# Host-side packing of the weight matrices into per-block contiguous layout, with a two-part channel re-layout transfer and a new interleave of the recurrence with the convolution branch

A Trainium2 kernel in raw Bass for eight cores, reviewed for correctness before it was run.

## The reference

~~~python
import jax, jax.numpy as jnp
from jax import lax
import numpy as np
D_MODEL = 1024
BATCH = 8
SEQ = 2048
DEPTH = 2
CHUNK = 64
PLE_DIM = 256
EPS = 1e-6
HG_HEADS = 4
HG_DK = 128
HG_DV = 128
HG_WIDTH = HG_HEADS * HG_DK
CONV_WIDTH = 512
CONV_K = 31
D_FF = 2816
FFN_CONV_K = 3
COL_Q = HG_WIDTH
COL_F = HG_WIDTH
COL_I = HG_HEADS * HG_DV
COL_OG = HG_HEADS * HG_DV
COL_GLU = 2 * CONV_WIDTH
COL_GATE = 2 * D_MODEL
SPLITS = tuple(int(v) for v in np.cumsum([COL_Q, COL_F, COL_I, COL_OG, COL_GLU, D_MODEL]))
IN_COLS = COL_Q + COL_F + COL_I + COL_OG + COL_GLU + COL_GATE
kernel_name = "hybrid_hgrn2_conformer_convffn_ple"
def rmsnorm(x, g):
    xf = x.astype(jnp.float32)
    y = xf * lax.rsqrt(jnp.mean(xf * xf, axis=-1, keepdims=True) + EPS)
    return (y * g.astype(jnp.float32)).astype(x.dtype)
def layernorm(x, g, b):
    xf = x.astype(jnp.float32)
    mu = jnp.mean(xf, axis=-1, keepdims=True)
    var = jnp.mean(jnp.square(xf - mu), axis=-1, keepdims=True)
    y = (xf - mu) * lax.rsqrt(var + EPS)
    return (y * g.astype(jnp.float32) + b.astype(jnp.float32)).astype(x.dtype)
def causal_dwconv(x, w, b):
    k, c = w.shape
    y = lax.conv_general_dilated(
        x, w[:, None, :].astype(x.dtype), window_strides=(1,), padding=[(k - 1, 0)],
        dimension_numbers=("NWC", "WIO", "NWC"), feature_group_count=c)
    return y + b.astype(x.dtype)
def hgrn2_recurrence(q, k, v, log_f):
    bsz, seq, h, dk = q.shape
    dv = v.shape[-1]
    nc = seq // CHUNK
    def to_chunks(t):
        return t.astype(jnp.float32).reshape(bsz, nc, CHUNK, h, t.shape[-1]).transpose(1, 0, 3, 2, 4)
    qc, kc, vc, gc = to_chunks(q), to_chunks(k), to_chunks(v), to_chunks(log_f)
    mask = jnp.tril(jnp.ones((CHUNK, CHUNK), dtype=bool))[:, :, None]
    def step(state, inp):
        qb, kb, vb, gb = inp
        cum = jnp.cumsum(gb, axis=-2)
        o_inter = jnp.einsum("bhtk,bhkv->bhtv", qb * jnp.exp(cum), state)
        diff = cum[:, :, :, None, :] - cum[:, :, None, :, :]
        decay = jnp.exp(jnp.where(mask, diff, -jnp.inf))
        scores = jnp.einsum("bhtk,bhsk,bhtsk->bhts", qb, kb, decay)
        o_intra = jnp.einsum("bhts,bhsv->bhtv", scores, vb)
        last = cum[:, :, -1:, :]
        new_state = (jnp.exp(last[:, :, 0, :])[..., None] * state
                     + jnp.einsum("bhsk,bhsv->bhkv", kb * jnp.exp(last - cum), vb))
        return new_state, o_inter + o_intra
    s0 = jnp.zeros((bsz, h, dk, dv), jnp.float32)
    _, out = lax.scan(step, s0, (qc, kc, vc, gc))
    return out.transpose(1, 0, 3, 2, 4).reshape(bsz, seq, h, dv)
def setup_inputs(seed: int = 0) -> dict:
    key = jax.random.key(seed)
    ks = iter(jax.random.split(key, 32))
    nrm = lambda shape, scale: jax.random.normal(next(ks), shape, jnp.float32) * scale
    gain = lambda shape: 1.0 + nrm(shape, 0.01)
    return {
        "x": nrm((BATCH, SEQ, D_MODEL), 1.0),
        "p": nrm((DEPTH, BATCH, SEQ, PLE_DIM), 1.0),
        "g_mix": gain((DEPTH, D_MODEL)),
        "w_in": nrm((DEPTH, D_MODEL, IN_COLS), D_MODEL ** -0.5),
        "hg_lb_logits": nrm((DEPTH, HG_WIDTH), 0.5),
        "hg_norm_g": gain((DEPTH, HG_DV)),
        "w_br_a": nrm((DEPTH, HG_HEADS * HG_DV, D_MODEL), (HG_HEADS * HG_DV) ** -0.5),
        "b_glu": nrm((DEPTH, COL_GLU), 0.01),
        "conv_w": nrm((DEPTH, CONV_K, CONV_WIDTH), CONV_K ** -0.5),
        "conv_b": nrm((DEPTH, CONV_WIDTH), 0.01),
        "ln_g": gain((DEPTH, CONV_WIDTH)),
        "ln_b": nrm((DEPTH, CONV_WIDTH), 0.01),
        "w_br_b": nrm((DEPTH, CONV_WIDTH, D_MODEL), CONV_WIDTH ** -0.5),
        "w_out": nrm((DEPTH, D_MODEL, D_MODEL), D_MODEL ** -0.5),
        "g_ffn": gain((DEPTH, D_MODEL)),
        "w_up": nrm((DEPTH, D_MODEL, 2 * D_FF), D_MODEL ** -0.5),
        "ffn_conv_w": nrm((DEPTH, FFN_CONV_K, 2 * D_FF), FFN_CONV_K ** -0.5),
        "ffn_conv_b": nrm((DEPTH, 2 * D_FF), 0.01),
        "w_down": nrm((DEPTH, D_FF, D_MODEL), D_FF ** -0.5),
        "g_ple": gain((DEPTH, D_MODEL)),
        "w_ple_gate": nrm((DEPTH, D_MODEL, D_MODEL), D_MODEL ** -0.5),
        "w_ple_proj": nrm((DEPTH, PLE_DIM, D_MODEL), PLE_DIM ** -0.5),
        "g_final": gain((D_MODEL,)),
    }
def reference(x, p, g_mix, w_in, hg_lb_logits, hg_norm_g, w_br_a, b_glu, conv_w, conv_b,
              ln_g, ln_b, w_br_b, w_out, g_ffn, w_up, ffn_conv_w, ffn_conv_b, w_down,
              g_ple, w_ple_gate, w_ple_proj, g_final):
    bsz, seq, _ = x.shape
    lb_all = jnp.cumsum(jax.nn.softmax(hg_lb_logits.astype(jnp.float32), axis=0), axis=0)
    lb_all = lb_all - lb_all[0:1]
    for i in range(DEPTH):
        h = rmsnorm(x, g_mix[i])
        proj = h @ w_in[i]
        zq, zf, zi, zog, zglu, zga, zgb = jnp.split(proj, SPLITS, axis=-1)
        lb = lb_all[i]
        log_f = jnp.logaddexp(jnp.log(lb), jnp.log1p(-lb) + jax.nn.log_sigmoid(zf.astype(jnp.float32)))
        k_in = -jnp.expm1(log_f)
        q = jax.nn.silu(zq.astype(jnp.float32))
        o = hgrn2_recurrence(q.reshape(bsz, seq, HG_HEADS, HG_DK),
                             k_in.reshape(bsz, seq, HG_HEADS, HG_DK),
                             zi.reshape(bsz, seq, HG_HEADS, HG_DV),
                             log_f.reshape(bsz, seq, HG_HEADS, HG_DK))
        o = rmsnorm(o, hg_norm_g[i]).reshape(bsz, seq, HG_HEADS * HG_DV)
        o = (o * jax.nn.silu(zog.astype(jnp.float32))).astype(x.dtype)
        y_a = o @ w_br_a[i]
        u = zglu + b_glu[i]
        u = u[..., :CONV_WIDTH] * jax.nn.sigmoid(u[..., CONV_WIDTH:])
        u = causal_dwconv(u, conv_w[i], conv_b[i])
        u = jax.nn.silu(layernorm(u, ln_g[i], ln_b[i]))
        y_b = u @ w_br_b[i]
        y = jax.nn.sigmoid(zga) * y_a + jax.nn.sigmoid(zgb) * y_b
        x = x + y @ w_out[i]
        hf = rmsnorm(x, g_ffn[i])
        up = causal_dwconv(hf @ w_up[i], ffn_conv_w[i], ffn_conv_b[i])
        x = x + (jax.nn.silu(up[..., :D_FF]) * up[..., D_FF:]) @ w_down[i]
        gate = jax.nn.sigmoid(rmsnorm(x, g_ple[i]) @ w_ple_gate[i])
        x = x + gate * (p[i] @ w_ple_proj[i])
    return rmsnorm(x, g_final)
~~~

## The kernel before

This version passed the check below.

Parts that the change does not touch are left out, as marked.

~~~python
from contextlib import ExitStack
import numpy as np
import concourse.bass as bass
import concourse.mybir as mybir
from concourse.bass_utils import run_bass_kernel_spmd
F32 = mybir.dt.float32
BF16 = mybir.dt.bfloat16
AF = mybir.ActivationFunctionType
ALU = mybir.AluOpType
D = 1024
SEQ = 2048
T = 1024
NHALF = 2
DEPTH = 2
EPS = 1e-6
DFF = 2816
PH = 4
NG = 16
NLAG = 9
TAU = T // PH
HALO = NLAG - 1
NCOL = 280
C_GMIX, C_GFFN, C_GPLE, C_GFIN, C_HGN, C_BGLU, C_CB, C_LNG, C_LNB, C_FW, C_FB, C_LG0, C_LG1 = (
    0, 8, 16, 24, 32, 33, 41, 57, 73, 89, 221, 265, 269)
NCONST = 128 + 128 + 512 + 32 + 128
ARENA = 77824
NSLOT = 5
class Tl:
    __slots__ = ("ap", "w", "r", "dsem", "dcnt", "name", "dead")
    def __init__(self, ap, name=""):
        self.ap = ap
        self.w = None
# ... lines 33 to 37 left out
class Bank:
    __slots__ = ("ap", "parts")
    def __init__(self, ap, parts):
        self.ap = ap
        self.parts = parts
# ... lines 43 to 49 left out
class Prog:
    ENG = ("pe", "act", "dve", "pool", "sp")
    def __init__(self, nc, es):
# ... lines 53 to 56 left out
        self.sem = {e: es.enter_context(nc.semaphore("s_" + e)) for e in self.ENG}
        self.seen = {e: {} for e in self.ENG}
        self.nsem = 0
    def new_sem(self):
        self.nsem += 1
        return self.es.enter_context(self.nc.semaphore("d%d" % self.nsem))
    def _wait(self, eng, deps):
        for k, v in deps.items():
# ... lines 65 to 67 left out
            sem = self.sem[k] if isinstance(k, str) else k
            self.q[eng].append(lambda e, sem=sem, v=v: e.wait_ge(sem, v))
    def _deps(self, eng, reads, writes):
        deps = {}
# ... lines 72 to 86 left out
        return deps
    def op(self, eng, fn, reads=(), writes=(), inc=True):
        self._wait(eng, self._deps(eng, reads, writes))
        if inc:
            self.cnt[eng] += 1
            c = self.cnt[eng]
            sem = self.sem[eng]
            self.q[eng].append(lambda e, fn=fn, sem=sem: fn(e).then_inc(sem, 1))
        else:
            c = self.cnt[eng] + 1
# ... lines 97 to 100 left out
        for t in _flat(writes):
            t.w = (eng, c)
            t.r = {}
    def dma(self, eng, fn, out_t=None, in_t=None, sem_t=None):
        reads = [in_t] if in_t is not None else []
        writes = [out_t] if out_t is not None else []
        self._wait(eng, self._deps(eng, reads, writes))
        st = out_t if out_t is not None else sem_t
        if st.dsem is None:
            st.dsem = self.new_sem()
        st.dcnt += 16
        sem, v = st.dsem, st.dcnt
        self.q[eng].append(lambda e, fn=fn, sem=sem: fn(e).then_inc(sem, 16))
        if out_t is not None:
            out_t.w = (sem, v)
            out_t.r = {}
        if in_t is not None:
            in_t.r[sem] = v
    def dmas(self, fns, out_t, ins=()):
        for eng in sorted({e for e, _ in fns}):
            self._wait(eng, self._deps(eng, ins, [out_t]))
        if out_t.dsem is None:
            out_t.dsem = self.new_sem()
        sem = out_t.dsem
        for eng, fn in fns:
            out_t.dcnt += 16
            self.q[eng].append(lambda e, fn=fn, sem=sem: fn(e).then_inc(sem, 16))
        out_t.w = (sem, out_t.dcnt)
        out_t.r = {}
        for t in _flat(ins):
            t.r[sem] = out_t.dcnt
    def run(self, block):
# ... lines 133 to 146 left out
        def _(e):
            for f in q["pool"]:
                f(e)
        @block.sync
        def _(e):
            for f in q["sp"]:
                f(e)
def build_nc(n_layers=DEPTH):
    nc = bass.Bass("TRN2", target_bir_lowering=False)
    dr = {}
    def din(name, shape):
        dr[name] = nc.dram_tensor(name, list(shape), F32, kind="ExternalInput").ap()
        return dr[name]
    xT = din("xT", [D, SEQ])
    pT = din("pT", [DEPTH, 256, SEQ])
    cvec_d = din("cvec", [DEPTH, 128, NCOL])
    const_d = din("consts", [128, NCONST])
    cwv_d = din("cwv", [DEPTH, 128, NG * NLAG * PH])
    w_in = din("w_in", [DEPTH, D, 5120])
    w_br_a = din("w_br_a", [DEPTH, 512, D])
    w_br_b = din("w_br_b", [DEPTH, 512, D])
    w_out = din("w_out", [DEPTH, D, D])
    w_up = din("w_up", [DEPTH, D, 2 * DFF])
    w_down = din("w_down", [DEPTH, DFF, D])
    w_pg = din("w_ple_gate", [DEPTH, D, D])
    w_pp = din("w_ple_proj", [DEPTH, 256, D])
    scr_u = [nc.dram_tensor("scr_u%d" % i, [128, T], BF16, kind="Internal").ap() for i in range(4)]
    scr_dg = [[nc.dram_tensor("scr_dg%d_%d" % (l, g), [128, NLAG * 128], BF16, kind="Internal").ap() for g in range(NG)]
              for l in range(DEPTH)]
    scr_n = nc.dram_tensor("scr_n", [4, 128, T], BF16, kind="Internal").ap()
    scr_rs = [nc.dram_tensor("scr_rs%d" % i, [1, T], F32, kind="Internal").ap() for i in range(NHALF)]
    outT = nc.dram_tensor("outT", [D, SEQ], F32, kind="ExternalOutput").ap()
    with ExitStack() as es:
        x_sb = es.enter_context(nc.sbuf_tensor("x_sb", [128, 8, SEQ], F32))
        h_sb = es.enter_context(nc.sbuf_tensor("h_sb", [128, 8, T], BF16))
        ws_sb = es.enter_context(nc.sbuf_tensor("ws_sb", [128, NSLOT, 4096], BF16))
        ar = es.enter_context(nc.sbuf_tensor("arena", [128, ARENA // 2], BF16))
        cv_sb = es.enter_context(nc.sbuf_tensor("cv_sb", [128, DEPTH, NCOL], F32))
        ident_sb = es.enter_context(nc.sbuf_tensor("ident", [128, 128], BF16))
        ones_sb = es.enter_context(nc.sbuf_tensor("ones", [128, 128], BF16))
        mask_sb = es.enter_context(nc.sbuf_tensor("mask", [128, 128], F32))
        smask_sb = es.enter_context(nc.sbuf_tensor("smask", [128, 512], F32))
        S32_sb = es.enter_context(nc.sbuf_tensor("S32", [128, 512], F32))
        uhalo_sb = es.enter_context(nc.sbuf_tensor("uhalo", [128, NG, HALO], BF16))
        cwv_sb = es.enter_context(nc.sbuf_tensor("cwv_sb", [128, DEPTH, NG, NLAG * PH], BF16))
        i32_sb = es.enter_context(nc.sbuf_tensor("i32", [128, 32], BF16))
        ones4_sb = es.enter_context(nc.sbuf_tensor("ones4", [128, 128], BF16))
        stash_sb = es.enter_context(nc.sbuf_tensor("stash", [128, 44, 2], BF16))
        lb_sb = es.enter_context(nc.sbuf_tensor("lb", [128, 4, 4], F32))
        lbc_sb = es.enter_context(nc.sbuf_tensor("lbc", [128, 2, 4], F32))
        hsm_sb = es.enter_context(nc.sbuf_tensor("hsm", [128, 3, 32], F32))
        lbs_sb = es.enter_context(nc.sbuf_tensor("lbs", [128, 2, 2, 4], F32))
        pss = [es.enter_context(nc.psum_tensor("ps%d" % i, [128, 1024], F32)) for i in range(4)]
        P = Prog(nc, es)
# ... lines 201 to 205 left out
        slots = [Tl(ws_sb[:, i, :], "slot%d" % i) for i in range(NSLOT)]
        cv = [Tl(cv_sb[:, l, :], "cv%d" % l) for l in range(DEPTH)]
        ident = Tl(ident_sb[:], "ident")
        ones = Tl(ones_sb[:], "ones")
# ... lines 210 to 214 left out
        su_t = [Tl(scr_u[i], "scr_u%d" % i) for i in range(4)]
        dg_t = [[Tl(scr_dg[l][g], "scr_dg%d_%d" % (l, g)) for g in range(NG)] for l in range(DEPTH)]
        sn_t = [Tl(scr_n[i], "scr_n%d" % i) for i in range(4)]
        cwv = [Tl(cwv_sb[:, l], "cwv%d" % l) for l in range(DEPTH)]
        i32 = Tl(i32_sb[:], "i32")
        ones4 = Tl(ones4_sb[:], "ones4")
# ... lines 221 to 242 left out
        named = {}
        def AR(off, nbytes, dtype=BF16, name=""):
            assert off % 4 == 0 and nbytes % 4 == 0 and off + nbytes <= ARENA, (name, off, nbytes)
            v = ar[:, off // 2:(off + nbytes) // 2]
# ... lines 247 to 254 left out
            for (o, e_, old) in live:
                if o < off + nbytes and off < e_:
# ... lines 257 to 264 left out
                    if o < off:
                        keep.append((o, off, old))
                    if off + nbytes < e_:
                        keep.append((off + nbytes, e_, old))
                else:
                    keep.append((o, e_, old))
            live[:] = keep
            live.append((off, off + nbytes, t))
            return t
        def mm(out_t, out_ap, l_t, l_ap, r_t, r_ap, start, stop, inc):
# ... lines 275 to 302 left out
        wstate = {"emitted": 0, "released": -1}
        def wadd(fns):
            blocks.append(fns)
            return len(blocks) - 1
        def w_emit_upto(n):
            while wstate["emitted"] < min(n + 1, len(blocks)):
                i = wstate["emitted"]
                st = slots[i % NSLOT]
                P.dmas([("pool", lambda e, fn=fn, st=st: fn(e, st.ap)) for fn in blocks[i]], st)
                wstate["emitted"] += 1
        def wtile(i):
            assert i < wstate["emitted"], (i, wstate)
            assert i > wstate["released"]
            return slots[i % NSLOT]
        def wrel(i):
            assert i == wstate["released"] + 1, (i, wstate)
            wstate["released"] = i
            w_emit_upto(i + NSLOT)
        def blk_k(src, l, k, c0, ncol):
            def fn(e, sap):
                return e.dma_start(out=sap[:, 0:k * ncol].rearrange("p (k n) -> p k n", k=k),
                                   in_=src[l, :, c0:c0 + ncol].rearrange("(k p) n -> p k n", p=128))
            return fn
        def blk_br(l, c0):
            def fa(e, sap):
                return e.dma_start(out=sap[:, 0:2048].rearrange("p (k n) -> p k n", k=4),
                                   in_=w_br_a[l, :, c0:c0 + 512].rearrange("(k p) n -> p k n", p=128))
            def fb(e, sap):
                return e.dma_start(out=sap[:, 2048:4096].rearrange("p (k n) -> p k n", k=4),
                                   in_=w_br_b[l, :, c0:c0 + 512].rearrange("(k p) n -> p k n", p=128))
            return [fa, fb]
        def blk_wd(l, kh, c0):
            def fn(e, sap):
                return e.dma_start(out=sap[:, 0:2816].rearrange("p (k n) -> p k n", k=11),
                                   in_=w_down[l, kh * 1408:(kh + 1) * 1408, c0:c0 + 256].rearrange("(k p) n -> p k n", p=128))
            return fn
        def plan_pass(l, stages, vfirst):
            W = {}
            if "mix" in stages:
                order = (("f", 1), ("q", 0), ("v", 2), ("og", 3), ("glub", 5), ("glua", 4))
                if vfirst:
                    order = (order[2],) + order[:2] + order[3:]
                for nm, b in order:
                    W[nm] = wadd([blk_k(w_in, l, 8, b * 512, 512)])
                W["ga0"] = wadd([blk_k(w_in, l, 8, 3072, 512)])
                W["gb0"] = wadd([blk_k(w_in, l, 8, 4096, 512)])
                W["br0"] = wadd(blk_br(l, 0))
                W["ga1"] = wadd([blk_k(w_in, l, 8, 3584, 512)])
                W["br1"] = wadd(blk_br(l, 512))
                W["gb1"] = wadd([blk_k(w_in, l, 8, 4608, 512)])
                for ob in range(2):
                    W["wo%d" % ob] = wadd([blk_k(w_out, l, 8, ob * 512, 512)])
            if "ffn" in stages:
                for g in range(6):
                    nco = 512 if g < 5 else 256
                    W["ug%d" % g] = wadd([blk_k(w_up, l, 8, g * 512, nco)])
                    W["uv%d" % g] = wadd([blk_k(w_up, l, 8, DFF + g * 512, nco)])
                for cb in range(4):
                    W["wd%d_0" % cb] = wadd([blk_wd(l, 0, cb * 256)])
                    W["wd%d_1" % cb] = wadd([blk_wd(l, 1, cb * 256)])
            if "ple" in stages:
                for ob in range(2):
                    W["pg%d" % ob] = wadd([blk_k(w_pg, l, 8, ob * 512, 512)])
                    W["pp%d" % ob] = wadd([blk_k(w_pp, l, 2, ob * 512, 512)])
            return W
        plans = {}
        for l in range(n_layers):
            for stage in ("mix", "ffn", "ple"):
                for hf in range(NHALF):
                    plans[(l, stage, hf)] = plan_pass(l, [stage], l == 0 and hf == 0)
        P.dma("sp", lambda e: e.dma_start(out=cv[0].ap, in_=cvec_d[0, :, :]), out_t=cv[0])
        def load_x(hf, t_):
            c0 = hf * T + t_ * 512
            for kc in range(8):
                P.dma("sp", lambda e, kc=kc: e.dma_start(out=xt[kc][hf][t_].ap, in_=xT[kc * 128:(kc + 1) * 128, c0:c0 + 512]),
                      out_t=xt[kc][hf][t_])
        pcs = {}
        sidx = {"v": 0, "f": 1, "q": 2, "og": 3}
        def load_piece(nm, hd):
            st = slots[sidx[nm]]
            b = {"f": 1, "q": 0, "v": 2, "og": 3}[nm]
            c0, n = (b * 512, 512) if nm == "v" else (b * 512 + hd * 128, 128)
            o0 = 0 if nm == "v" else hd * 128
            t = pcs[nm, hd] = Tl(None, "piece_%s%d" % (nm, hd))
            P.dma("pool", lambda e: e.dma_start(out=st.ap.rearrange("p (k n) -> p k n", k=8)[:, :, o0:o0 + n],
                                                in_=w_in[0, :, c0:c0 + n].rearrange("(k p) n -> p k n", p=128)), out_t=t)
        def landed(t):
            return {t.dsem: t.dcnt}
        load_x(0, 0)
        P._wait("pool", landed(xt[3][0][0]))
        for hd in range(2):
            for nm in ("f", "q", "og"):
                load_piece(nm, hd)
        P._wait("sp", landed(pcs["q", 1]))
        load_x(0, 1)
        P._wait("pool", landed(xt[3][0][1]))
        for nm in ("f", "q", "og"):
            load_piece(nm, 2)
        P.dma("pool", lambda e: e.dma_start(out=ident.ap, in_=const_d[:, 0:128]), out_t=ident)
        load_piece("v", 0)
        for nm in ("f", "q", "og"):
            load_piece(nm, 3)
        P.dma("sp", lambda e: e.dma_start(out=mask.ap, in_=const_d[:, 128:256]), out_t=mask)
        P.dma("sp", lambda e: e.dma_start(out=cv[1].ap, in_=cvec_d[1, :, :]), out_t=cv[1])
        wstate["emitted"] = 4
        mset(smask, smask.ap, 1.0)
# ... lines 409 to 424 left out
        NSCR = 65536
        def norm_steps(l, hf, gcol, dst, act_only):
            nsq = [AR(NSCR + i * 1024, 1024, BF16, "nsq%d" % i) for i in range(8)]
            nrs = [AR(NSCR + 8192 + i * 2048, 2048, F32, "nrs%d" % i) for i in range(2)]
# ... lines 429 to 440 left out
            def root(t_):
                act(nrs[t_], nrs[t_].ap, ss[t_], ss[t_].ap, AF.Ln, bias=EPS, scale=1.0 / D)
                act(nrs[t_], nrs[t_].ap, nrs[t_], nrs[t_].ap, AF.Exp, scale=-0.5)
            def scaled(t_, k0):
                for kc in range(k0, k0 + 4):
                    stt(dst[kc][t_], dst[kc][t_].ap, xt[kc][hf][t_], xt[kc][hf][t_].ap, cv[l].ap[:, gcol + kc:gcol + kc + 1],
                        nrs[t_], nrs[t_].ap, ALU.mult, ALU.mult, rd=[cv[l]])
            squares(0)
# ... lines 449 to 468 left out
        class Acc:
            def __init__(self, hf, base=NSCR, rsb=NSCR + 4096, lag=3, late=False, direct=False):
                self.hf, self.rsb, self.lag, self.late, self.direct = hf, rsb, lag, late, direct
                self.sq = [AR(base + i * 2048, 2048, BF16, "asq%d" % i) for i in range(lag + 1)]
# ... lines 473 to 494 left out
            def finish(self):
# ... lines 496 to 501 left out
                if not self.direct:
                    d_ = rs_t[self.hf]
                    P.dma("sp", lambda e: e.dma_start(out=d_.ap, in_=rs.ap[0:1, :]), out_t=d_, in_t=rs)
        def load_rs(hf):
            rs2 = AR(NSCR + 8192, 4096, F32, "rs2")
            d_ = rs_t[hf]
            P.dma("sp", lambda e: e.dma_start(out=rs2.ap, in_=d_.ap.to_broadcast([128, T])), out_t=rs2, in_t=d_)
            return rs2
        def scale_steps(l, hf, gcol, dst, acc=None):
            rs2 = load_rs(hf) if acc is None else acc[0].rs
            yield
            n = 0
            for i in range(6):
                for _ in range(3 if i < 4 else 2):
                    t_, kc = n // 8, n % 8
                    n += 1
                    stt(dst[kc][t_], dst[kc][t_].ap, xt[kc][hf][t_], xt[kc][hf][t_].ap, cv[l].ap[:, gcol + kc:gcol + kc + 1],
                        rs2, rs2.ap[:, t_ * 512:(t_ + 1) * 512], ALU.mult, ALU.mult, rd=[cv[l]])
                yield
        st_sq = [AR(8192 + i * 1024, 1024, BF16, "ssq%d" % i) for i in range(4)]
        st_rs = [AR(12288 + i * 2048, 2048, F32, "srs%d" % i) for i in range(2)]
        def start_norm(t_):
            b = ps()
            for kc in range(8):
                q_, xk = st_sq[kc % 4], xt[kc][0][t_]
                if kc % 2 == 0:
                    act(q_, q_.ap, xk, xk.ap, AF.Square)
                else:
                    tt(q_, q_.ap, xk, xk.ap, xk, xk.ap, ALU.mult)
                mm(b, b.ap, ones, ones.ap, q_, q_.ap, kc == 0, kc == 7, True)
            r_ = st_rs[t_]
            act(r_, r_.ap, b, b.ap, AF.Ln, bias=EPS, scale=1.0 / D)
# ... lines 534 to 545 left out
            tt(d, d.ap.rearrange("p (m c) -> p m c", c=32), i32, i32.ap.unsqueeze(1).to_broadcast([128, NLAG * PH, 32]),
               cwv[l], cwv[l].ap[:, g, :].unsqueeze(2).to_broadcast([128, NLAG * PH, 32]), ALU.mult, eng=eng)
        def taps_ahead(l, side):
            ring_ = [AR(53280 + i * 2304, 2304, BF16, "tap%d" % i) for i in range(4)]
            for g in range(NG):
                if g % 2 == 0:
                    next(side, None)
                d = ring_[g % 4]
                build_taps(l, g, d, "dve")
                P.dma("sp", lambda e, d=d, g=g: e.dma_start(out=dg_t[l][g].ap, in_=d.ap), out_t=dg_t[l][g], in_t=d)
                if g % 2 == 1:
                    yield
        def kview(st, k, ncol):
            return st.ap[:, 0:k * ncol].rearrange("p (k n) -> p k n", k=k)
        def mixer(l, hf, W):
            cvl = cv[l]
            set_banks(range(8), range(4))
            wf, wq = wtile(W["f"]), wtile(W["q"])
            wfv, wqv = kview(wf, 8, 512), kview(wq, 8, 512)
            wv, wg = wtile(W["v"]), wtile(W["og"])
            wvv, wgv = kview(wv, 8, 512), kview(wg, 8, 512)
            early = l == 0 and hf == 0
            def gate_mm(hd, t_, which):
                hs = slice(hd * 128, (hd + 1) * 128)
                p_ = ps()
                w_, wv_ = {"f": (wf, wfv), "q": (wq, wqv), "og": (wg, wgv), "v": (wv, wvv)}[which]
                if early:
                    w_ = Bank(None, (w_, pcs[which, 0 if which == "v" else hd]))
                for kc in range(8):
                    x_ = h[kc][t_]
                    if which == "v":
                        mm(p_, p_.ap, x_, x_.ap[:, hs], w_, wv_[:, kc, :], kc == 0, kc == 7, kc == 7)
                    else:
                        mm(p_, p_.ap, w_, wv_[:, kc, hs], x_, x_.ap, kc == 0, kc == 7, kc == 7)
                return p_
            first = [{}, {}]
            if not early:
                for hd, nm in ((0, "f"), (0, "q"), (0, None), (0, "v"), (1, "f"), (1, "q"), (1, "v"), (0, "og"), (1, "og")):
                    if nm is None:
                        flush()
                    else:
                        first[hd][nm] = gate_mm(hd, 0, nm)
            sog = [AR(c * 1024, 1024, BF16, "sog%d" % c) for c in range(8)]
            sogv = ar[:, 0:4096].rearrange("p (c h t) -> p c h t", c=8, h=4)
            CB = 16384
            QT = [AR(CB + c * 3072, 1024, BF16, "QT%d" % c) for c in range(8)]
            KT = [AR(CB + c * 3072 + 1024, 1024, BF16, "KT%d" % c) for c in range(8)]
# ... lines 593 to 607 left out
            def tset(hd, t_):
                return tmp[t_ if early and hd >= 2 else hd % 2]
            def gate_og(hd, t_, pz):
                cs = slice(t_ * 4, (t_ + 1) * 4)
# ... lines 612 to 769 left out
            UW = TAU + HALO
            uP = [AR(57344 + cc * 4 * UW * 2, 4 * UW * 2, BF16, "uP%d" % cc) for cc in range(4)]
            uPv = [t.ap.rearrange("p (q t) -> p q t", q=4) for t in uP]
            NDG = 4
# ... lines 774 to 791 left out
            def fill_steps():
# ... lines 793 to 798 left out
                for cc in range(4):
                    usv = us[cc % 2].ap.rearrange("p (f t) -> p f t", f=PH)
                    for t_ in range(2):
# ... lines 802 to 806 left out
                        sg = sgt[t_]
                        act(sg, sg.ap, pg, pg.ap, AF.Sigmoid, bias=cvl.ap[:, C_BGLU + 4 + cc:C_BGLU + 5 + cc], rd=[cvl])
                        yield
                        pa = ps()
# ... lines 811 to 820 left out
                for g2 in range(NG // 2):
# ... lines 822 to 825 left out
                    for j in range(2):
                        g = 2 * g2 + j
                        q_ = g % 4
                        d = dgP[g % NDG]
                        for m in range(NLAG):
                            mm(pc, pc.ap[:, j * TAU:(j + 1) * TAU], d, d.ap[:, m * 128:(m + 1) * 128],
                               uP[cc], uPv[cc][:, q_, HALO - m:HALO - m + TAU], m == 0, m == NLAG - 1, m == NLAG - 1)
                    for j in range(2):
                        g = 2 * g2 + j
                        q_ = g % 4
                        act(uc32[cc], uc32[cc].ap[:, q_ * TAU:(q_ + 1) * TAU], pc, pc.ap[:, j * TAU:(j + 1) * TAU], AF.Identity,
                            bias=cvl.ap[:, C_CB + g:C_CB + g + 1], rd=[cvl])
                        if g + NDG < NG:
# ... lines 839 to 848 left out
                for cc in range(4):
                    for src_, dst_ in ((ucb[cc], p1), (sqb[cc], p2)):
                        for q_ in range(4):
                            mm(dst_, dst_.ap[:, 0:TAU], ones4, ones4.ap, src_, src_.ap[:, q_ * TAU:(q_ + 1) * TAU],
                               cc == 0 and q_ == 0, cc == 3 and q_ == 3, q_ == 3)
                    yield
                P._wait("pool", {"pe": P.cnt["pe"]})
                wrel(W["glub"])
                mt, vt = AR(65792, 1024, F32, "mt"), AR(66816, 1024, F32, "vt")
                act(mt, mt.ap, p1, p1.ap[:, 0:TAU], AF.Identity, scale=1.0 / 512)
                tt(vt, vt.ap, mt, mt.ap, mt, mt.ap, ALU.mult)
                stt(vt, vt.ap, p2, p2.ap[:, 0:TAU], 1.0 / 512, vt, vt.ap, ALU.mult, ALU.subtract)
                act(vt, vt.ap, vt, vt.ap, AF.Ln, bias=EPS)
                act(vt, vt.ap, vt, vt.ap, AF.Exp, scale=-0.5)
                lnst["mt"], lnst["vt"] = mt, vt
            n_side = 29 if early else 28
            n_main = 28
            lead, tail = (4, 0) if early else (5, 1)
            done = 0
            for i, _ in enumerate(fill_steps()):
                while done < n_side and done * (n_main - lead - tail) < (i + 1 - lead) * n_side:
                    next(rec, None)
                    done += 1
            for _ in rec:
                pass
            un = [AR(57344 + cc * 2112, 2048, BF16, "un%d" % cc) for cc in range(4)]
            ucs = AR(8192, 8192, BF16, "ucs")
            def ln_dve(cc):
                mt, vt = lnst["mt"], lnst["vt"]
                v3 = uc32[cc].ap.rearrange("p (q t) -> p q t", q=4)
                tt(uc32[cc], v3, uc32[cc], v3, mt, mt.ap.unsqueeze(1).to_broadcast([128, 4, TAU]), ALU.subtract)
                tt(uc32[cc], v3, uc32[cc], v3, vt, vt.ap.unsqueeze(1).to_broadcast([128, 4, TAU]), ALU.mult)
            def ln_act(cc):
                v3 = uc32[cc].ap.rearrange("p (q t) -> p q t", q=4)
                for q_ in range(4):
                    g = 4 * cc + q_
                    act(un[cc], un[cc].ap[:, q_ * TAU:(q_ + 1) * TAU], uc32[cc], v3[:, q_, :], AF.Silu,
                        bias=cvl.ap[:, C_LNB + g:C_LNB + g + 1], scale=cvl.ap[:, C_LNG + g:C_LNG + g + 1], rd=[cvl])
                P.dma("sp", lambda e: e.dma_start(out=sn_t[cc].ap, in_=un[cc].ap), out_t=sn_t[cc], in_t=un[cc])
            def to_channels():
                src = scr_n.rearrange("k (f c) (q t) -> q c k f t", f=PH, q=4)
                dst = ar[:, 4096:8192].rearrange("p (k f t) -> p k f t", k=4, f=PH)
                P.dmas([("sp", lambda e, q_=q_: e.dma_start(out=dst[32 * q_:32 * q_ + 32], in_=src[q_])) for q_ in range(4)], ucs, sn_t)
            set_banks(range(8), range(4))
            t1s = [AR(32768 + i * 4096, 4096, F32, "t1_%d" % i) for i in range(4)]
            sig = [AR(49152 + i * 4096, 4096, F32, "sig%d" % i) for i in range(2)]
            nsig = [0]
            def branch_a(ob, oi):
                wga, wbr = wtile(W["ga%d" % ob]), wtile(W["br%d" % ob])
                gav = kview(wga, 8, 512)
                brav = wbr.ap[:, 0:2048].rearrange("p (k n) -> p k n", k=4)
                os_ = slice(oi * 128, (oi + 1) * 128)
                pA, pC = ps2(), ps2()
                for t_ in range(2):
                    sl = slice(t_ * 512, (t_ + 1) * 512)
# ... lines 904 to 913 left out
                stt(t1s[oi], t1s[oi].ap, s_, s_.ap, 1.0, pC, pC.ap, ALU.add, ALU.mult)
            def branch_b(ob, oi):
                wgb, wbr = wtile(W["gb%d" % ob]), wtile(W["br%d" % ob])
                gbv = kview(wgb, 8, 512)
                brbv = wbr.ap[:, 2048:4096].rearrange("p (k n) -> p k n", k=4)
                os_ = slice(oi * 128, (oi + 1) * 128)
                oc = ob * 4 + oi
                pB, pD = ps2(), ps2()
                for t_ in range(2):
# ... lines 923 to 925 left out
                for t_ in range(2):
                    sl = slice(t_ * 512, (t_ + 1) * 512)
                    for kc in range(4):
                        mm(pD, pD.ap[:, sl], wbr, brbv[:, kc, os_], ucs, ucs.ap[:, kc * T + t_ * 512:kc * T + (t_ + 1) * 512], kc == 0, kc == 3, kc == 3)
                s_ = sig[nsig[0] % 2]
                nsig[0] += 1
                act(s_, s_.ap, pB, pB.ap, AF.Tanh, scale=0.5)
                stt(s_, s_.ap.rearrange("p (t f) -> p t f", f=PH), s_, s_.ap.rearrange("p (t f) -> p t f", f=PH), 1.0,
                    pD, pD.ap.rearrange("p (f t) -> p t f", f=PH), ALU.add, ALU.mult)
                if y[oc] is None:
                    y[oc] = AR(16384 + oc * 2048, 2048, BF16, "y%d" % oc)
                tt(y[oc], y[oc].ap, t1s[oi], t1s[oi].ap, s_, s_.ap, ALU.add)
            y = [None] * 8
            ln_dve(0)
            ln_dve(1)
            branch_a(0, 0)
            ln_act(0)
            ln_dve(2)
            ln_dve(3)
            ln_act(1)
            branch_a(0, 1)
            ln_act(2)
            ln_act(3)
            to_channels()
            P._wait("pool", landed(ucs))
            wrel(W["glua"])
            branch_a(0, 2)
            branch_a(0, 3)
            for oi in range(4):
                branch_b(0, oi)
            wrel(W["ga0"])
            wrel(W["gb0"])
            wrel(W["br0"])
            for oi in range(4):
                branch_a(1, oi)
                branch_b(1, oi)
            wrel(W["ga1"])
            wrel(W["br1"])
            wrel(W["gb1"])
            npair = 2 if l == 0 and hf == 0 else 3
            set_banks((4, 5), range(npair))
            acc = Acc(hf, 57344, 61440) if l == 0 and hf == 0 else Acc(hf)
            pend.append(acc.finish)
            for ob in range(2):
                wo = wtile(W["wo%d" % ob])
                wov = kview(wo, 8, 512)
                pos = [None] * 4
                def wo_mm(oi, ks):
# ... lines 974 to 976 left out
                    for t_ in range(2):
                        sl = slice(t_ * 512, (t_ + 1) * 512)
                        for kc in ks:
                            mm(po, po.ap[:, sl], wo, wov[:, kc, oi * 128:(oi + 1) * 128], y[kc], y[kc].ap[:, sl], kc == 0, kc == 7, kc == 7)
                nfirst = npair if ob == 0 else 0
                for oi in range(nfirst):
                    wo_mm(oi, range(6))
                for oi in range(4):
                    oc = ob * 4 + oi
                    wo_mm(oi, range(6, 8) if oi < nfirst else range(8))
                    po = pos[oi]
                    stt(xs[oc][hf], xs[oc][hf].ap, po, po.ap, 0.5, xs[oc][hf], xs[oc][hf].ap, ALU.mult, ALU.add)
                    acc.step(oc)
                    yield
                wrel(W["wo%d" % ob])
        def ple_in(l, hf):
            pbt = AR(45056 + hf * 4096, 4096, BF16, "pb%d" % hf)
            pbv = pbt.ap.rearrange("p (k n) -> p k n", k=2)
            P.dma("pool", lambda e: e.dma_start(out=pbv, in_=pT[l, :, hf * T:(hf + 1) * T].rearrange("(k p) n -> p k n", p=128)), out_t=pbt)
            return pbt, pbv
        def ffn(l, hf, W, pb):
            cvl = cv[l]
            set_banks(range(8), range(4))
            def up_mm(g, ji, gv):
                nj = 4 if g < 5 else 2
                wt_ = wtile(W[("ug%d", "uv%d")[gv] % g])
                wvw = kview(wt_, 8, 128 * nj)
                pz = ps2()
                for t_ in range(2):
# ... lines 1006 to 1012 left out
            ZW = 1028
# ... lines 1014 to 1100 left out
        def ple(l, hf, W, h, pbt, pbv):
# ... lines 1102 to 1118 left out
            tp2 = [AR(8192 + i * 4096, 4096, F32, "ptp%d" % i) for i in range(2)]
            def gated(oc, pg, pp):
                sg, tp = sg2[oc % 2], tp2[oc % 2]
                if oc == 0 and hf == 0:
# ... lines 1123 to 1145 left out
        class Side:
            def __init__(self, cls, key):
                self.cls, self.key = cls, key
            def __getitem__(self, i):
                return self.cls[self.key]
        def ple_last(l, W, h, pbt, pbv):
# ... lines 1152 to 1159 left out
            rst = [AR(69632 + i * 2048, 2048, F32, "lrs%d" % i) for i in range(2)]
            def blk(n):
                t_, oc = n // 8, n % 8
                os_ = slice(oc % 4 * 128, (oc % 4 + 1) * 128)
# ... lines 1164 to 1230 left out
        start_norm(0)
        P._wait("sp", landed(pcs["og", 3]))
        load_x(1, 0)
        load_x(1, 1)
# ... lines 1235 to 1239 left out
        for l in range(n_layers):
# ... lines 1241 to 1252 left out
            else:
                ple_last(l, plans[(l, "ple", 1)], hp, *pb[1])
        P._wait("sp", {t.dsem: t.dcnt for t in out_tiles})
        P.run(block)
    return nc
def _cvec(inp):
    cv = np.zeros((DEPTH, 128, NCOL), np.float32)
    f = lambda a: np.asarray(a, np.float32)
    for l in range(DEPTH):
        cv[l, :, C_GMIX:C_GMIX + 8] = f(inp["g_mix"])[l].reshape(8, 128).T
        cv[l, :, C_GFFN:C_GFFN + 8] = f(inp["g_ffn"])[l].reshape(8, 128).T
        cv[l, :, C_GPLE:C_GPLE + 8] = f(inp["g_ple"])[l].reshape(8, 128).T
        cv[l, :, C_GFIN:C_GFIN + 8] = f(inp["g_final"]).reshape(8, 128).T
        cv[l, :, C_HGN] = f(inp["hg_norm_g"])[l]
        cv[l, :, C_BGLU:C_BGLU + 8] = f(inp["b_glu"])[l].reshape(8, 128).T
        for col, name in ((C_CB, "conv_b"), (C_LNG, "ln_g"), (C_LNB, "ln_b")):
            cv[l, :, col:col + NG] = np.tile(f(inp[name])[l].reshape(NG, 32).T, (PH, 1))
        cv[l, :, C_FW:C_FW + 132] = f(inp["ffn_conv_w"])[l].reshape(3, 44, 128).transpose(2, 1, 0).reshape(128, 132)
        cv[l, :, C_FB:C_FB + 44] = f(inp["ffn_conv_b"])[l].reshape(44, 128).T
        cv[l, :, C_LG0:C_LG0 + 4] = f(inp["hg_lb_logits"])[0].reshape(4, 128).T
        cv[l, :, C_LG1:C_LG1 + 4] = f(inp["hg_lb_logits"])[1].reshape(4, 128).T
    return cv
def _cwv(inp):
    w = np.asarray(inp["conv_w"], np.float32)
    out = np.zeros((DEPTH, PH, 32, NG, NLAG, PH), np.float32)
    for m in range(NLAG):
        for a in range(PH):
            for b in range(PH):
                d = PH * m + b - a
                if 0 <= d <= 30:
                    out[:, a, :, :, m, b] = w[:, 30 - d, :].reshape(DEPTH, NG, 32).transpose(0, 2, 1)
    return out.reshape(DEPTH, 128, NG * NLAG * PH)
def _consts():
    c = np.zeros((128, NCONST), np.float32)
    c[:, 0:128] = np.eye(128, dtype=np.float32)
    s = np.arange(128)[:, None]
    t = np.arange(128)[None, :]
    c[:, 128:256] = (t >= s).astype(np.float32)
    sm = np.ones((128, 512), np.float32)
    sm[:, 0::128] = 0.0
    c[:, 256:768] = sm
    c[:, 768:800] = np.tile(np.eye(32, dtype=np.float32), (PH, 1))
    c[:, 800:928] = np.kron(np.eye(PH, dtype=np.float32), np.ones((32, 32), np.float32))
    return c
_NC_CACHE = {}
def kernel(**inputs):
    inp = {k: np.asarray(v) for k, v in inputs.items()}
    key = DEPTH
    if key not in _NC_CACHE:
        _NC_CACHE[key] = build_nc(DEPTH)
    nc = _NC_CACHE[key]
    x = np.asarray(inp["x"], np.float32)
    p = np.asarray(inp["p"], np.float32)
    cvec = _cvec(inp)
    consts = _consts()
    cwv = _cwv(inp)
    shared = {k: np.ascontiguousarray(inp[k], dtype=np.float32) for k in
              ("w_in", "w_br_a", "w_br_b", "w_out", "w_up", "w_down", "w_ple_gate", "w_ple_proj")}
    in_maps = []
    for b in range(8):
        m = dict(shared)
        m["xT"] = np.ascontiguousarray(x[b].T)
        m["pT"] = np.ascontiguousarray(p[:, b].transpose(0, 2, 1))
        m["cvec"] = cvec
        m["consts"] = consts
        m["cwv"] = cwv
        in_maps.append(m)
    res = run_bass_kernel_spmd(nc, in_maps, core_ids=list(range(8)))
    out = np.stack([np.ascontiguousarray(res.results[b]["outT"].T) for b in range(8)], axis=0)
    return out.astype(np.float32)
~~~

## The change

The weights are rearranged on the host so that each weight block is already a [128, n] image of its SBUF slot, and each block load becomes one DMA with long contiguous rows. The f, q and og blocks are packed head by head, so that the first pass can still load them in per-head pieces, and `HeadMajor` gives the matmuls the matching view. `to_channels` is split into two halves so that the first two channel groups move while the last two are still being normalised. The `lead` and `tail` values are retuned so that the recurrence finishes a little earlier beside the convolution branch.

~~~diff
--- before.py
+++ after.py
@@ -161,16 +161,15 @@
     pT = din("pT", [DEPTH, 256, SEQ])
     cvec_d = din("cvec", [DEPTH, 128, NCOL])
     const_d = din("consts", [128, NCONST])
     cwv_d = din("cwv", [DEPTH, 128, NG * NLAG * PH])
-    w_in = din("w_in", [DEPTH, D, 5120])
-    w_br_a = din("w_br_a", [DEPTH, 512, D])
-    w_br_b = din("w_br_b", [DEPTH, 512, D])
-    w_out = din("w_out", [DEPTH, D, D])
-    w_up = din("w_up", [DEPTH, D, 2 * DFF])
-    w_down = din("w_down", [DEPTH, DFF, D])
-    w_pg = din("w_ple_gate", [DEPTH, D, D])
-    w_pp = din("w_ple_proj", [DEPTH, 256, D])
+    w_in = din("w_in", [DEPTH, 10, 128, 4096])
+    w_br = din("w_br", [DEPTH, 2, 128, 4096])
+    w_out = din("w_out", [DEPTH, 2, 128, 4096])
+    w_up = din("w_up", [DEPTH, 2, 128, 8 * DFF])
+    w_down = din("w_down", [DEPTH, 8, 128, 2816])
+    w_pg = din("w_ple_gate", [DEPTH, 2, 128, 4096])
+    w_pp = din("w_ple_proj", [DEPTH, 2, 128, 1024])
     scr_u = [nc.dram_tensor("scr_u%d" % i, [128, T], BF16, kind="Internal").ap() for i in range(4)]
     scr_dg = [[nc.dram_tensor("scr_dg%d_%d" % (l, g), [128, NLAG * 128], BF16, kind="Internal").ap() for g in range(NG)]
               for l in range(DEPTH)]
     scr_n = nc.dram_tensor("scr_n", [4, 128, T], BF16, kind="Internal").ap()
@@ -317,54 +316,40 @@
         def wrel(i):
             assert i == wstate["released"] + 1, (i, wstate)
             wstate["released"] = i
             w_emit_upto(i + NSLOT)
-        def blk_k(src, l, k, c0, ncol):
+        def blk(src, n):
             def fn(e, sap):
-                return e.dma_start(out=sap[:, 0:k * ncol].rearrange("p (k n) -> p k n", k=k),
-                                   in_=src[l, :, c0:c0 + ncol].rearrange("(k p) n -> p k n", p=128))
-            return fn
-        def blk_br(l, c0):
-            def fa(e, sap):
-                return e.dma_start(out=sap[:, 0:2048].rearrange("p (k n) -> p k n", k=4),
-                                   in_=w_br_a[l, :, c0:c0 + 512].rearrange("(k p) n -> p k n", p=128))
-            def fb(e, sap):
-                return e.dma_start(out=sap[:, 2048:4096].rearrange("p (k n) -> p k n", k=4),
-                                   in_=w_br_b[l, :, c0:c0 + 512].rearrange("(k p) n -> p k n", p=128))
-            return [fa, fb]
-        def blk_wd(l, kh, c0):
-            def fn(e, sap):
-                return e.dma_start(out=sap[:, 0:2816].rearrange("p (k n) -> p k n", k=11),
-                                   in_=w_down[l, kh * 1408:(kh + 1) * 1408, c0:c0 + 256].rearrange("(k p) n -> p k n", p=128))
-            return fn
+                return e.dma_start(out=sap[:, 0:n], in_=src)
+            return [fn]
         def plan_pass(l, stages, vfirst):
             W = {}
             if "mix" in stages:
                 order = (("f", 1), ("q", 0), ("v", 2), ("og", 3), ("glub", 5), ("glua", 4))
                 if vfirst:
                     order = (order[2],) + order[:2] + order[3:]
                 for nm, b in order:
-                    W[nm] = wadd([blk_k(w_in, l, 8, b * 512, 512)])
-                W["ga0"] = wadd([blk_k(w_in, l, 8, 3072, 512)])
-                W["gb0"] = wadd([blk_k(w_in, l, 8, 4096, 512)])
-                W["br0"] = wadd(blk_br(l, 0))
-                W["ga1"] = wadd([blk_k(w_in, l, 8, 3584, 512)])
-                W["br1"] = wadd(blk_br(l, 512))
-                W["gb1"] = wadd([blk_k(w_in, l, 8, 4608, 512)])
+                    W[nm] = wadd(blk(w_in[l, b], 4096))
+                W["ga0"] = wadd(blk(w_in[l, 6], 4096))
+                W["gb0"] = wadd(blk(w_in[l, 8], 4096))
+                W["br0"] = wadd(blk(w_br[l, 0], 4096))
+                W["ga1"] = wadd(blk(w_in[l, 7], 4096))
+                W["br1"] = wadd(blk(w_br[l, 1], 4096))
+                W["gb1"] = wadd(blk(w_in[l, 9], 4096))
                 for ob in range(2):
-                    W["wo%d" % ob] = wadd([blk_k(w_out, l, 8, ob * 512, 512)])
+                    W["wo%d" % ob] = wadd(blk(w_out[l, ob], 4096))
             if "ffn" in stages:
                 for g in range(6):
-                    nco = 512 if g < 5 else 256
-                    W["ug%d" % g] = wadd([blk_k(w_up, l, 8, g * 512, nco)])
-                    W["uv%d" % g] = wadd([blk_k(w_up, l, 8, DFF + g * 512, nco)])
+                    n = 4096 if g < 5 else 2048
+                    W["ug%d" % g] = wadd(blk(w_up[l, 0, :, g * 4096:g * 4096 + n], n))
+                    W["uv%d" % g] = wadd(blk(w_up[l, 1, :, g * 4096:g * 4096 + n], n))
                 for cb in range(4):
-                    W["wd%d_0" % cb] = wadd([blk_wd(l, 0, cb * 256)])
-                    W["wd%d_1" % cb] = wadd([blk_wd(l, 1, cb * 256)])
+                    W["wd%d_0" % cb] = wadd(blk(w_down[l, cb * 2], 2816))
+                    W["wd%d_1" % cb] = wadd(blk(w_down[l, cb * 2 + 1], 2816))
             if "ple" in stages:
                 for ob in range(2):
-                    W["pg%d" % ob] = wadd([blk_k(w_pg, l, 8, ob * 512, 512)])
-                    W["pp%d" % ob] = wadd([blk_k(w_pp, l, 2, ob * 512, 512)])
+                    W["pg%d" % ob] = wadd(blk(w_pg[l, ob], 4096))
+                    W["pp%d" % ob] = wadd(blk(w_pp[l, ob], 1024))
             return W
         plans = {}
         for l in range(n_layers):
             for stage in ("mix", "ffn", "ple"):
@@ -380,13 +365,11 @@
         sidx = {"v": 0, "f": 1, "q": 2, "og": 3}
         def load_piece(nm, hd):
             st = slots[sidx[nm]]
             b = {"f": 1, "q": 0, "v": 2, "og": 3}[nm]
-            c0, n = (b * 512, 512) if nm == "v" else (b * 512 + hd * 128, 128)
-            o0 = 0 if nm == "v" else hd * 128
+            o0, n = (0, 4096) if nm == "v" else (hd * 1024, 1024)
             t = pcs[nm, hd] = Tl(None, "piece_%s%d" % (nm, hd))
-            P.dma("pool", lambda e: e.dma_start(out=st.ap.rearrange("p (k n) -> p k n", k=8)[:, :, o0:o0 + n],
-                                                in_=w_in[0, :, c0:c0 + n].rearrange("(k p) n -> p k n", p=128)), out_t=t)
+            P.dma("pool", lambda e: e.dma_start(out=st.ap[:, o0:o0 + n], in_=w_in[0, b, :, o0:o0 + n]), out_t=t)
         def landed(t):
             return {t.dsem: t.dcnt}
         load_x(0, 0)
         P._wait("pool", landed(xt[3][0][0]))
@@ -554,17 +537,24 @@
                 build_taps(l, g, d, "dve")
                 P.dma("sp", lambda e, d=d, g=g: e.dma_start(out=dg_t[l][g].ap, in_=d.ap), out_t=dg_t[l][g], in_t=d)
                 if g % 2 == 1:
                     yield
+        class HeadMajor:
+            def __init__(self, ap):
+                self.ap = ap
+            def __getitem__(self, key):
+                _, kc, cols = key
+                o = cols.start * 8 + kc * 128
+                return self.ap[:, o:o + 128]
         def kview(st, k, ncol):
             return st.ap[:, 0:k * ncol].rearrange("p (k n) -> p k n", k=k)
         def mixer(l, hf, W):
             cvl = cv[l]
             set_banks(range(8), range(4))
             wf, wq = wtile(W["f"]), wtile(W["q"])
-            wfv, wqv = kview(wf, 8, 512), kview(wq, 8, 512)
+            wfv, wqv = HeadMajor(wf.ap), HeadMajor(wq.ap)
             wv, wg = wtile(W["v"]), wtile(W["og"])
-            wvv, wgv = kview(wv, 8, 512), kview(wg, 8, 512)
+            wvv, wgv = kview(wv, 8, 512), HeadMajor(wg.ap)
             early = l == 0 and hf == 0
             def gate_mm(hd, t_, which):
                 hs = slice(hd * 128, (hd + 1) * 128)
                 p_ = ps()
@@ -862,9 +852,9 @@
                 act(vt, vt.ap, vt, vt.ap, AF.Exp, scale=-0.5)
                 lnst["mt"], lnst["vt"] = mt, vt
             n_side = 29 if early else 28
             n_main = 28
-            lead, tail = (4, 0) if early else (5, 1)
+            lead, tail = (6, 2) if early else (5, 3)
             done = 0
             for i, _ in enumerate(fill_steps()):
                 while done < n_side and done * (n_main - lead - tail) < (i + 1 - lead) * n_side:
                     next(rec, None)
@@ -884,12 +874,13 @@
                     g = 4 * cc + q_
                     act(un[cc], un[cc].ap[:, q_ * TAU:(q_ + 1) * TAU], uc32[cc], v3[:, q_, :], AF.Silu,
                         bias=cvl.ap[:, C_LNB + g:C_LNB + g + 1], scale=cvl.ap[:, C_LNG + g:C_LNG + g + 1], rd=[cvl])
                 P.dma("sp", lambda e: e.dma_start(out=sn_t[cc].ap, in_=un[cc].ap), out_t=sn_t[cc], in_t=un[cc])
-            def to_channels():
+            def to_channels(k0):
                 src = scr_n.rearrange("k (f c) (q t) -> q c k f t", f=PH, q=4)
                 dst = ar[:, 4096:8192].rearrange("p (k f t) -> p k f t", k=4, f=PH)
-                P.dmas([("sp", lambda e, q_=q_: e.dma_start(out=dst[32 * q_:32 * q_ + 32], in_=src[q_])) for q_ in range(4)], ucs, sn_t)
+                P.dmas([("sp", lambda e, q_=q_: e.dma_start(out=dst[32 * q_:32 * q_ + 32, k0:k0 + 2], in_=src[q_, :, k0:k0 + 2]))
+                        for q_ in range(4)], ucs, sn_t[k0:k0 + 2])
             set_banks(range(8), range(4))
             t1s = [AR(32768 + i * 4096, 4096, F32, "t1_%d" % i) for i in range(4)]
             sig = [AR(49152 + i * 4096, 4096, F32, "sig%d" % i) for i in range(2)]
             nsig = [0]
@@ -942,12 +933,13 @@
             ln_act(0)
             ln_dve(2)
             ln_dve(3)
             ln_act(1)
+            to_channels(0)
             branch_a(0, 1)
             ln_act(2)
             ln_act(3)
-            to_channels()
+            to_channels(2)
             P._wait("pool", landed(ucs))
             wrel(W["glua"])
             branch_a(0, 2)
             branch_a(0, 3)
@@ -1293,8 +1285,33 @@
     c[:, 256:768] = sm
     c[:, 768:800] = np.tile(np.eye(32, dtype=np.float32), (PH, 1))
     c[:, 800:928] = np.kron(np.eye(PH, dtype=np.float32), np.ones((32, 32), np.float32))
     return c
+def _cols(w, n):
+    l, k, c = w.shape
+    return w.reshape(l, k // 128, 128, c // n, n).transpose(0, 3, 2, 1, 4).reshape(l, c // n, 128, (k // 128) * n)
+def _weights(inp):
+    f = lambda k: np.asarray(inp[k], np.float32)
+    w_in = _cols(f("w_in"), 512).copy()
+    heads = _cols(f("w_in"), 128)
+    for b in (0, 1, 3):
+        w_in[:, b] = heads[:, b * 4:b * 4 + 4].transpose(0, 2, 1, 3).reshape(DEPTH, 128, 4096)
+    up = f("w_up").reshape(DEPTH, D, 2, DFF)
+    ups = []
+    for gv in range(2):
+        u = up[:, :, gv]
+        ups.append(np.concatenate([_cols(u[:, :, g * 512:min((g + 1) * 512, DFF)], min(512, DFF - g * 512))[:, 0]
+                                   for g in range(6)], axis=2))
+    wd = f("w_down").reshape(DEPTH, 2, 1408, D)
+    wd = np.stack([_cols(wd[:, kh], 256) for kh in range(2)], axis=2)
+    out = {"w_in": w_in,
+           "w_br": np.concatenate([_cols(f("w_br_a"), 512), _cols(f("w_br_b"), 512)], axis=3),
+           "w_out": _cols(f("w_out"), 512),
+           "w_up": np.stack(ups, axis=1),
+           "w_down": wd.reshape(DEPTH, 8, 128, 2816),
+           "w_ple_gate": _cols(f("w_ple_gate"), 512),
+           "w_ple_proj": _cols(f("w_ple_proj"), 512)}
+    return {k: np.ascontiguousarray(v) for k, v in out.items()}
 _NC_CACHE = {}
 def kernel(**inputs):
     inp = {k: np.asarray(v) for k, v in inputs.items()}
     key = DEPTH
@@ -1305,10 +1322,9 @@
     p = np.asarray(inp["p"], np.float32)
     cvec = _cvec(inp)
     consts = _consts()
     cwv = _cwv(inp)
-    shared = {k: np.ascontiguousarray(inp[k], dtype=np.float32) for k in
-              ("w_in", "w_br_a", "w_br_b", "w_out", "w_up", "w_down", "w_ple_gate", "w_ple_proj")}
+    shared = _weights(inp)
     in_maps = []
     for b in range(8):
         m = dict(shared)
         m["xT"] = np.ascontiguousarray(x[b].T)
~~~

## The check

The check is the build for the chip, then a run in the instruction-level simulator with its race detector on. The run must end, and the outputs must be finite and agree with the reference within bounds. The ways it can end:

A. it passes
B. a data race: two accesses to the same memory (SBUF, PSUM or DRAM) that nothing orders, a PSUM bank conflict among them
C. a semaphore race: a wait that different increments can meet, or an increment or clear that is not ordered with a wait and can change what the wait sees
D. deadlock or hang: instructions wait on each other for ever, whether the build finds the cycle, the simulator stops, or the run times out
E. NaN or inf turns up in an output or on the way
F. wrong values: finite, but they differ from the reference by more than the check allows
G. a read of memory that was never written or still holds another tile's data, or an access out of bounds
H. the build refuses the kernel: no space, an operand or instruction that the hardware rules do not allow, or a check of the builder such as low-precision accumulation
I. the chip stops the program with an error

## The review, before the run

**Packed layouts (highest risk: silent wrong values).** `_cols(w, n)` gives `[l, b][p, kc*n + j] = w[l, kc*128 + p, b*n + j]`. That is the order that `kview`'s `"p (k n) -> p k n"` expects.
- `w_in`: 5120/512 = 10 blocks. Old offsets 3072, 3584, 4096 and 4608 are blocks 6, 7, 8 and 9. `ga0`, `ga1`, `gb0` and `gb1` use exactly those.
- Head-major blocks 0, 1, 3: `heads[:, b*4:b*4+4]` transposed gives column `hd*1024 + kc*128 + j`. `HeadMajor` computes `cols.start * 8 + kc * 128`, and `hs` starts at `hd*128`, so the two agree. Block 2 (`v`) stays k-major and keeps `kview`.
- `w_br`: a in 0:2048 and b in 2048:4096, as `brav` and `brbv` read them.
- `w_up`: 5·4096 + 2048 = 22528 = 8·2816. The last group has n = 2048 and is read with `kview(wt_, 8, 256)`.
- `w_down`: stacking on axis 2 gives index `cb*2 + kh`, with 11·256 = 2816 columns.
- `w_out`, `w_ple_gate` and `w_ple_proj` match their declared shapes, and the dictionary keys match the `din` names.

**Slot loads.** `blk` returns a one-element list, which is what `wadd` stores. The loads still go out on `pool`, which the fp32 to bf16 cast needs (the Trainium skill, "DMA: Bandwidth & Descriptors"). The largest source row is 16 KiB. The later `def blk(n)` is local to `ple_last`, so the loads here still use the outer `blk`.

**Early pieces.** Each piece fills columns `hd*1024` to `hd*1024 + 1023` of its slot, and `v` fills all 4096. The pieces are disjoint. `gate_mm` still depends on both the slot and `pcs[...]`, so each matmul waits for the piece that holds its columns.

**Split `to_channels`.** Both calls write `ucs` and share its semaphore.
- The first call waits for `sn_t[0:2]` and adds 4·16 = 64. The second has `ucs` as its write, so the write-after-write dependency makes `sp` wait for 64 before it issues.
- The value 64 can therefore be met only by the first four transfers, and 128 only by all eight. `landed(ucs)` and the `branch_b` matmuls wait for the final count.
- Shapes are [32, 2, 4, 256] on both sides. The first call reads only `scr_n[0:2]`, so the later stores to `scr_n[2]` and `scr_n[3]` do not touch what it reads.
- The `sp` order is store 0, store 1, half one, store 2, store 3, half two. Of this pass's work, stores 2 and 3 need only ACT's `un`, which does not wait on this pass's `ucs`, so there is no cycle.

**Interleave (least trusted, since `rec` and parts of `fill_steps` are not shown).** Arena regions and `wrel` order could depend on relative progress.
- Early: the rate changes from 29/24 to 29/20 side steps per main step. After i = 15 both versions have done 15 side steps. Before that the new one is behind by two or three; from there it is level or ahead.
- Any late convolution buffer laid over consumed recurrence tiles therefore sees at least the old progress.
- The first main steps ran before any recurrence step even with `lead` 4, so `glua` and `glub` cannot rely on a release inside `rec`.
- Other passes: `lead` stays 5 and the rate goes from 28/22 to 28/20, so the recurrence is never behind.
- At most two side steps fall between main steps in steady state, as before, and fewer fall while `p1` and `p2` are held open. Bank rotation is not made harder.
- `rec` now ends at i = 25 (early) or i = 24, before `wrel(W["glub"])`.
- Dependencies are derived from emission order, so a reorder moves the waits with it.

**Numerics.** Operands, contraction order and dtypes are unchanged.

Chances: A 89, B 3, C 1, D 1, E 0.5, F 2.5, G 1, H 1.5, I 0.5.

Forecast: A

## The result

The version passed the check. It also gave the right result on a Trainium2 chip.

## Why

The run passed, so these are the arrangements that kept it right. No run with a part left out is shown, so the slips below are "not run".

**Packed weights.** The host layout and the on-chip view must agree element for element. `_cols(w, n)` places `w[l, kc*128 + p, b*n + j]` at row `p`, column `kc*n + j` of block `b`. That is the order of `kview`'s `"p (k n) -> p k n"`.

Blocks 0, 1 and 3 of `w_in` are repacked as `hd*1024 + kc*128 + j`. `HeadMajor` reads `o = cols.start * 8 + kc * 128`, and `cols.start` is `hd*128`, so both give `hd*1024 + kc*128`. Block 2 stays k-major because the `v` matmul reads `wv_[:, kc, :]`, 512 columns at once, through `kview`.

Adding 2 to `for b in (0, 1, 3)`, or leaving `kview` on `wgv`, would have multiplied wrong weight elements (not run).

**Narrow and paired blocks.** The last `w_up` group is 256 columns wide. It is packed separately and loaded with `n = 4096 if g < 5 else 2048`, at offset 5·4096. The total is 22528 = `8 * DFF`. `w_down` is stacked on axis 2, so block `cb * 2 + kh` holds the right half. Stacking on axis 1 would have given index `kh*4 + cb` and mixed the halves (not run).

**Early pieces.** `load_piece` writes `st.ap[:, o0:o0 + n]` with `o0 = hd * 1024` for f, q and og, four disjoint ranges in each of their slots. Reading a piece depends on `pcs[...]` through `Bank(None, (w_, pcs[which, ...]))`. Head `hd` reads only its own range under the head-major layout. With a k-major layout and the same contiguous pieces, a head would have read columns brought by pieces it did not wait for (not run).

**Split `to_channels`.** The halves cover `k0:k0 + 2` on both the source and the destination, so they write disjoint parts of `ucs`. The first names `sn_t[0:2]` and is emitted after `ln_act(0)` and `ln_act(1)`. The second names `sn_t[2:4]` and is emitted after `ln_act(2)` and `ln_act(3)`.

Each half adds 64 to the semaphore of `ucs`. `landed(ucs)` and `branch_b` come after the second half, so they ask for its final count, 128 above the start. Only all eight transfers can reach that, whatever order they finish in. A reader emitted between the halves would have asked only for the first half's count (not run).

**Interleave.** In the early pass, side steps done after main step `i` go from ceil((i−3)·29/24) to ceil((i−5)·29/20). The new schedule is behind by at most three, at i = 5. It is level at i = 14, 15 and 16 and not behind after that. The recurrence is used up at i = 25 instead of 27. In the other passes it is used up at i = 24 instead of 26, and it is never behind. Both come before `wrel(W["glub"])`, which asserts the release order.

`_deps` runs as each operation is emitted, so its waits follow the new order.

**Not settled.** The body of `rec` and parts of `_deps`, `AR` and `fill_steps` are left out. That the delay early in the first pass disturbs no arena region or bank rests on the passing run rather than on a visible line. Whether the second half really waits for the first also lies in left-out lines, though the final count is safe either way. No timing is shown, so whether the change gained speed is unknown.

## On a chip

A simulator pass leaves open real completion timing: the Trainium skill's page "DMA: Bandwidth & Descriptors" says that nothing orders DMAs across the 16 engines and that only the full semaphore count means the data has landed, which is what the wait on `ucs` asks for in the code. This version was also reported right on a Trainium2 chip, which shows that it can run correctly there but does not cover every timing or show any speed.

## The review in hindsight

The forecast was right. The deciding step was index arithmetic done on both sides: "Head-major blocks 0, 1, 3 ... gives column `hd*1024 + kc*128 + j`. `HeadMajor` computes `cols.start * 8 + kc * 128`". Column order or block index was also checked for `w_br`, the short last `w_up` group and the `cb*2 + kh` order; for `w_out`, `w_ple_gate` and `w_ple_proj` the review compared only shapes and names, beyond the general match of `_cols` and `kview`. The second deciding step was the full-count argument for `ucs`.

Two details are loose. "Before that the new one is behind by two or three" overstates the early lag: it is 2 or 3 only from i = 4 to 9, then 1 or 0. The values 64 and 128 also assume that the semaphore of `ucs` starts at zero. If the tile keeps its count over passes, they are increments above the starting count. Neither changes the outcome. Naming the interleave as the least trusted place was sound, since the lines that would settle it are left out.

## What to carry to other kernels

When weights are repacked on the host, write out the flat column index from the packer and from the on-chip view and compare them for every block kind, above all the short last block and any block with its own order. When a load comes in pieces, check that each consumer reads only columns of the piece it waits for. When one transfer is split over a shared completion semaphore, check that every reader that uses all the parts is emitted after the last part and waits for the full count.
